# A change to a kernel

A Trainium2 kernel in Tile. Each change is traced through the code before it is run; then its result is given, and at the end why.

## The inputs

From the reference program:

~~~python
D_MODEL = 2048
BATCH = 1
SEQ = 256
DEPTH = 2
HEAD_DIM = 128
FOX_HEADS = 8
FOX_WIDTH = FOX_HEADS * HEAD_DIM
DSA_HEADS = 8
DSA_KV_HEADS = 2
DSA_WIDTH = DSA_HEADS * HEAD_DIM
DSA_KV_WIDTH = DSA_KV_HEADS * HEAD_DIM
IDX_HEADS = 16
IDX_DIM = 64
TOPK_MAX = 256
SSD_HEADS = 32
SSD_HEAD_DIM = 64
SSD_WIDTH = SSD_HEADS * SSD_HEAD_DIM
SSD_GROUPS = 4
SSD_STATE = 128
SSD_CHUNK = 128
CONV_WIDTH = 4
CONV_CH = SSD_WIDTH + 2 * SSD_GROUPS * SSD_STATE
N_BRANCH = 3
Q_BLOCK = 128
ROPE_THETA = 500000.0
ROPE_FRACTION = 4
EPS = 1e-6
SPLIT_SIZES = (
    FOX_WIDTH, FOX_WIDTH, FOX_WIDTH, FOX_HEADS, FOX_WIDTH,
    DSA_WIDTH, DSA_KV_WIDTH, DSA_KV_WIDTH,
    IDX_HEADS * IDX_DIM, IDX_DIM, IDX_HEADS, DSA_WIDTH,
    SSD_WIDTH, CONV_CH, SSD_HEADS,
    N_BRANCH * D_MODEL,
)
N_IN = sum(SPLIT_SIZES)
F32 = jnp.float32
DEPTH_2 = 1
LRU_WIDTH = D_MODEL
LRU_BLOCKS = 16
LRU_BLOCK_DIM = LRU_WIDTH // LRU_BLOCKS
LRU_C = 8.0
CONV_LEFT = 2
N_HEADS = 16
N_KV_HEADS = 4
def setup_inputs(seed=0):
    out = dict(first_inputs(seed))
    for name, value in second_inputs(seed + 1).items():
        if name != "x":
            out[name + "_2"] = value
    return out
def setup_inputs(seed=0):
    import zlib
    import numpy as np
    out = dict(_drawn_inputs(seed))
    spreads = {}
    factors = {'norm_w': 5.233,
     'b_ada': 2.821,
     'fox_q_norm': 8.0,
     'fox_k_norm': 8.0,
     'dsa_q_norm': 8.0,
     'dsa_k_norm': 8.0,
     'conv_b': 8.0,
     'd_skip': 23.384,
     'ssd_norm': 6.535,
     'b_merge': 8.0,
     'norm_pre_w_2': 2.691,
     'lru_b_r_2': 64.0,
     'lru_b_i_2': 64.0,
     'attn_sink_2': 64.0,
     'norm_post_w_2': 26.745,
     'conv_b_2': 6.787}
    for name, (base, spread) in spreads.items():
        noise = np.random.default_rng([zlib.crc32(name.encode()), seed]).standard_normal(out[name].shape)
        drawn = base * np.exp(spread * noise) if base else spread * noise
        out[name] = __import__('jax').numpy.asarray(drawn.astype(out[name].dtype))
    for name, factor in factors.items():
        out[name] = (out[name] * factor).astype(out[name].dtype)
    return out
~~~

## The kernel

This version passes the check below. Parts that the changes do not touch are left out, as marked.

~~~python
import math
from contextlib import ExitStack
import numpy as np
import concourse.bass as bass
import concourse.tile as tile
from concourse import mybir
F32 = mybir.dt.float32
F32R = mybir.dt.float32r
I32 = mybir.dt.int32
AF = mybir.ActivationFunctionType
OP = mybir.AluOpType
AX = mybir.AxisListType
PSUM = bass.MemoryType.PSUM
DRAM = bass.MemoryType.DRAM
T = 256
D = 2048
KT = D // 128
EPS = 1e-6
NEG = -1e30
USED = -3e38
HD = 128
# ... lines 22 to 27 stand in the diff
UL2, GL2, Q2, K2, V2, GA2, ML2, MA2 = 0, 2048, 4096, 6144, 6656, 7168, 9216, 11264
def cols(*spans):
    return list(spans)
def f_item(tag, l, src, spans, kt=KT, row0=0):
    return dict(kind="F", tag=tag, l=l, src=src, spans=spans, kt=kt, row0=row0, ng=kt // 8)
def t_item(tag, l, src, spans):
# ... lines 34 to 39 stand in the diff
    return f_span(c0, n)
def f_span(c0, n):
    return [(c0, c0 + n)]
def spread(items, extra, lo, hi):
    out = list(items[:lo])
    body = items[lo:hi]
    e = 0
    for i, it in enumerate(body):
        out.append(it)
        want = (i + 1) * len(extra) // len(body)
        out.extend(extra[e:want])
        e = want
    out.extend(items[hi:])
# ... lines 53 to 72 stand in the diff
            it.append(t_item(("dq", g), l, w, span(DQ + 512 * g, 512)))
        it.append(t_item(("dkv",), l, w, [(DK, DK + 256), (DV, DV + 256)]))
        for n in range(8):
            it.append(f_item(("dg", n), l, w, span(DG + 128 * n, 128)))
        for n in range(16):
            it.append(f_item(("mg", 2, n), l, w, span(MG + 4096 + 128 * n, 128)))
            it.append(f_item(("o", 2, n), l, "w_o_ssd", span(128 * n, 128)))
        for g in range(2):
            it.append(t_item(("fq", g), l, w, span(FQ + 512 * g, 512)))
        for g in range(2):
            it.append(t_item(("fk", g), l, w, span(FK + 512 * g, 512)))
        for g in range(2):
            it.append(t_item(("fv", g), l, w, span(FV + 512 * g, 512)))
        for n in range(8):
            it.append(f_item(("fg", n), l, w, span(FG + 128 * n, 128)))
        for b, src in ((1, "w_o_dsa"), (0, "w_o_fox")):
            for n in range(16):
                it.append(f_item(("mg", b, n), l, w, span(MG + 2048 * b + 128 * n, 128)))
# ... lines 91 to 97 stand in the diff
    l, w = 2, "w_in_2"
    it = []
    u = [f_item(("ul", n), l, w, span(UL2 + 128 * n, 128)) for n in range(16)]
    it.append(g_item(u[:4]))
    q = [t_item(("q2", g), l, w, span(Q2 + 512 * g, 512)) for g in range(4)]
    q += [t_item(("k2",), l, w, span(K2, 512)), t_item(("v2",), l, w, span(V2, 512))]
    rest = u[4:] + q
    lru = [dict(kind="R", tag=("lru", m), l=l, m=m, ng=1) for m in range(8)]
    g2 = [f_item(("gl", n), l, w, span(GL2 + 128 * n, 128)) for n in range(16)]
    it += u[4:8]
    it += [lru[0]] + u[8:10] + [lru[1]] + u[10:12] + [lru[2]] + u[12:14] + [lru[3]] + u[14:16] + [lru[4]]
    it += [q[0], lru[5], q[1], lru[6], q[2], lru[7]] + q[3:]
    it += g2
    it += [f_item(("ga", n), l, w, span(GA2 + 128 * n, 128)) for n in range(16)]
    for b, src, c0 in ((0, "w_proj_a_2", ML2), (1, "w_proj_b_2", MA2)):
        for n in range(16):
            it.append(f_item(("m2", b, n), l, w, span(c0 + 128 * n, 128)))
            it.append(f_item(("o2", b, n), l, src, span(128 * n, 128)))
    for n in range(16):
        it.append(f_item(("out2", n), l, "w_out_2", span(128 * n, 128)))
    out += it
    return out
def _take(w, spans):
    parts = []
    for a, b in spans:
        parts.append(np.zeros((w.shape[0], b), w.dtype) if a is None else w[:, a:b])
    return parts[0] if len(parts) == 1 else np.concatenate(parts, axis=1)
def pack_weights(inputs, items):
    ng = sum(it["ng"] for it in items)
# ... lines 127 to 133 stand in the diff
        dst = out[j:j + n]
        if kind == "F":
            w = _take(mat(it), it["spans"])
            dst.reshape(n, 128, 8, 128)[:] = w.reshape(n, 8, 128, 128).transpose(0, 2, 1, 3)
        elif kind == "T":
            w = _take(mat(it), it["spans"])
            dst.reshape(n, 128, 2, 512)[:] = w.reshape(n, 2, 128, 512).transpose(0, 2, 1, 3)
        elif kind == "G":
# ... lines 142 to 147 stand in the diff
        elif kind == "R":
            r, i = inputs["lru_w_r_2"][0], inputs["lru_w_i_2"][0]
            d = dst.reshape(128, 2, 4, 128)
            for s in range(2):
                nb = 2 * it["m"] + s
                for q, w in enumerate((r[0, nb], i[0, nb], r[1, nb], i[1, nb])):
# ... lines 154 to 158 left out
LCOLS = dict(nw=16, bada=48, cw=96, cb=24, dsk=16, ssdn=16, bm=48, fqn=1, fkn=1, dqn=1, dkn=1)
# ... lines 160 to 206 left out
def host_arrays(inputs):
    inputs = {k: np.asarray(v) for k, v in inputs.items()}
    xT = np.ascontiguousarray(inputs["x"][0].T.reshape(KT, 128, T))
    return dict(
        ws=pack_weights(inputs, plan()),
        xT=xT,
        c=np.ascontiguousarray(inputs["c"].reshape(D)),
        pos=np.ascontiguousarray(inputs["positions"].reshape(T)),
        lcols=np.stack([layer_cols(inputs, l) for l in range(2)]),
        lrows=np.stack([layer_rows(inputs, l) for l in range(2)]),
        bcols=block_cols(inputs),
        sink=np.ascontiguousarray(inputs["attn_sink_2"].reshape(16)),
        consts=constants(),
    )
WAIT = "wait"
LEAD = 3
RAW = 5
SPLIT = 4
class Side:
    def __init__(self, name, gen):
        self.name, self.gen, self.over = name, gen, False
    def step(self):
# ... lines 229 to 233 left out
def pipeline(stages, n, cost, ready=None):
    for t in range(n + len(stages) - 1):
        while ready is not None and t < n and not ready(t):
            yield WAIT
        for s in reversed(range(len(stages))):
            if 0 <= t - s < n:
# ... lines 240 to 246 stand in the diff
        self.V, self.S, self.G, self.E = nc.vector, nc.scalar, nc.gpsimd, nc.tensor
        pool = lambda name, bufs, **kw: ctx.enter_context(tc.tile_pool(name=name, bufs=bufs, **kw))
        self.pc = pool("const", 1)
        self.pw = pool("weights", 1)
        self.pu = pool("u", 1)
        self.pk = pool("work", 1)
# ... lines 253 to 259 stand in the diff
        return self.pk.tile(list(shape), dtype, name=f"{name}_{self.count}", tag="k1", bufs=K1)
    def k2(self, name, shape=(128, 512), dtype=F32):
        self.count += 1
        return self.pk.tile(list(shape), dtype, name=f"{name}_{self.count}", tag="k2", bufs=K2B)
    def small(self, name, shape, dtype=F32, bufs=8):
        self.count += 1
        return self.pk.tile(list(shape), dtype, name=f"{name}_{self.count}", tag="small", bufs=bufs)
    def mm(self):
        self.count += 1
        return self.ps.tile([128, 512], F32, name=f"mm_{self.count}", tag="mm", bufs=4)
    def bank(self, which, shape=(128, 512)):
        self.count += 1
        return self.ps.tile(list(shape), F32, name=f"{which}_{self.count}", tag=which, bufs=1)
    def const(self, name, shape, dtype=F32):
        return self.pc.tile(list(shape), dtype, name=name)
# ... lines 275 to 282 left out
    def require(self, *names):
        for name in names:
            s = self.named[name]
            n = 0
            while not s.over:
                if s.step() == WAIT:
                    raise RuntimeError(f"{name} waits for a later item")
                n += 1
            if n > 1:
                print(f"require {name}: {n} steps drained")
# ... lines 293 to 308 stand in the diff
        t = self.pw.tile([128, 1024], F32, name=f"raw_{j}", tag="raw", bufs=RAW)
        self.nc.sync.dma_start(t, self.ins["ws"][j])
        self.raw[j] = t
    def prep(self, j):
        if j >= len(self.slots):
            return
        it, gi = self.slots[j]
        raw = self.raw.pop(j)
        if it["kind"] == "A":
            self.ada_row(it, gi, raw)
        else:
            hi = self.pw.tile([128, 1024], F32R, name=f"hi_{j}", tag="hi", bufs=SPLIT)
            lo = self.pw.tile([128, 1024], F32R, name=f"lo_{j}", tag="lo", bufs=SPLIT)
# ... lines 322 to 324 left out
        self.load(j + RAW)
    def run(self):
        items = plan()
        self.slots = [(it, gi) for it in items for gi in range(it["ng"])]
        self.raw, self.hl, self.credit = {}, {}, 0.0
        for j in range(RAW):
            self.load(j)
        self.setup()
        for j in range(LEAD):
# ... lines 334 to 362 stand in the diff
            for kk in range(8):
                k = gi * 8 + kk
                s = slice(kk * 128, kk * 128 + 128)
                self.f_block(ps[0], hi[:, s], lo[:, s], cat(k), k == 0, k == it["kt"] - 1)
        elif kind == "G":
            for kk in range(2):
                k = gi * 2 + kk
                for i in range(4):
                    s = slice(kk * 512 + i * 128, kk * 512 + i * 128 + 128)
                    self.f_block(ps[i], hi[:, s], lo[:, s], cat(k), k == 0, k == KT - 1)
        elif kind == "T":
            for kk in range(2):
                k = gi * 2 + kk
                x = cat(k)
                h, l = hi[:, kk * 512:kk * 512 + 512], lo[:, kk * 512:kk * 512 + 512]
                for t in range(2):
                    xh = x[:, t * 128:t * 128 + 128]
                    xl = x[:, 256 + t * 128:256 + t * 128 + 128]
# ... lines 381 to 395 stand in the diff
        name = tag[0]
        if name in ("o", "out", "o2", "out2"):
            if name == "o":
                self.require({0: "fox", 1: "dsa", 2: "ssd"}[tag[1]] + str(l))
                src = {0: self.yfox, 1: self.ydsa, 2: self.yssd}[tag[1]]
            elif name == "o2":
                self.require(("ya", "yb")[tag[1]])
                src = (self.ya, self.yb)[tag[1]]
            else:
                src = self.mcat
            return lambda k: src[k]
        return lambda k: self.u[:, k]
    def split2(self, cat, z, scale=None):
        hi, lo = cat[:, 0:256], cat[:, 256:512]
# ... lines 410 to 415 left out
    def evac(self, p, name, wide=False):
        t = self.k2(name, (128, 256)) if wide else self.k1(name)
        self.S.copy(t, p[:, 256:512])
        self.V.tensor_add(t, p[:, 0:256], t)
        return t
    def setup(self):
        nc, V, S = self.nc, self.V, self.S
        co, nco = offsets(CONST)
        C = self.const("consts", [128, nco])
        nc.gpsimd.dma_start(C, self.ins["consts"])
        g = lambda k: C[:, co[k][0]:co[k][1]]
        self.ident, self.tri, self.ones = g("ident"), g("tri"), g("ones")
# ... lines 428 to 430 left out
        lo, nlo = offsets(LCOLS)
        ro, nro = offsets(LROWS)
        bo, nbo = offsets(BCOLS)
        self.lc, self.lr = [], []
        for l in range(2):
# ... lines 436 to 439 left out
            src = self.ins["lrows"][l]
# ... lines 441 to 446 left out
        src = self.ins["sink"]
        nc.gpsimd.dma_start(self.sink, bass.AP(tensor=src.tensor, offset=src.offset, ap=[[0, 128], [1, 16]]))
        posi = self.const("posi", [128, 2], I32)
        src = self.ins["pos"]
        nc.gpsimd.dma_start(posi, bass.AP(tensor=src.tensor, offset=src.offset, ap=[[1, 128], [128, 2]]))
        cb = [self.k2(f"cb{i}", (128, 512)) for i in range(4)]
        src = self.ins["c"]
# ... lines 454 to 462 left out
        self.mods = [self.const(f"mods_{l}", [128, 48]) for l in range(2)]
        self.s1 = [self.const(f"s1_{l}", [128, 16]) for l in range(2)]
# ... lines 465 to 472 left out
        for key in ("br", "bi"):
# ... lines 474 to 488 left out
        for quarter in (0.25, 0.0):
# ... lines 490 to 502 left out
            trig.append(o)
        cosv, sinv = trig
        self.rope = {}
        for half, a in ((16, 0), (8, 16)):
            c = self.const(f"ropec{half}", [128, 2, 2 * half])
            s = self.const(f"ropes{half}", [128, 2, 2 * half])
            V.tensor_copy(c[:, :, 0:half], cosv[:, :, a:a + half])
            V.tensor_copy(c[:, :, half:], cosv[:, :, a:a + half])
            V.tensor_scalar(s[:, :, 0:half], sinv[:, :, a:a + half], -1.0, None, op0=OP.mult)
            V.tensor_copy(s[:, :, half:], sinv[:, :, a:a + half])
            self.rope[half] = (c, s)
# ... lines 514 to 525 stand in the diff
        a, b, c = (self.small(f"sp{i}", sh) for i in range(3))
        V.scalar_tensor_tensor(a, z, -1.0, z, op0=OP.mult, op1=OP.max)
        self.S.activation(a, a, AF.Exp, scale=-1.0)
        V.tensor_scalar(b, a, 2.0, None, op0=OP.add)
# ... lines 530 to 534 left out
            V.scalar_tensor_tensor(c, c, 1.0 / d, b, op0=OP.add, op1=OP.mult)
# ... lines 536 to 545 stand in the diff
        V.scalar_tensor_tensor(t, t, -0.5, v, op0=OP.mult, op1=OP.mult)
        V.scalar_tensor_tensor(r, t, 1.5, r, op0=OP.add, op1=OP.mult)
    def rstd_of_stat(self):
        v, r, t = self.k1("ms"), self.k1("rstd"), self.k1("rt")
        self.V.tensor_scalar(v, self.stat, 1.0 / D, EPS, op0=OP.mult, op1=OP.add)
        self.S.activation(t, v, AF.Sqrt)
# ... lines 552 to 564 stand in the diff
                V.tensor_scalar(t, t, self.bc["nw"][:, k:k + 1], None, op0=OP.mult)
# ... lines 566 to 581 stand in the diff
            self.start_block2()
# ... lines 583 to 588 left out
    def finish_mods(self, l, a, b):
        V = self.V
        m = self.mods[l][:, a:b]
        V.tensor_add(m, self.mod4[l][:, 0, a:b], self.mod4[l][:, 1, a:b])
# ... lines 593 to 600 stand in the diff
        cb = c[:, None, :].to_broadcast([128, heads, w])
        a = self.k1("ra", (128, heads, w))
        b = self.k1("rb", (128, heads, w))
        V.tensor_mul(a, x[:, :, 0:w], cb)
        V.tensor_mul(b[:, :, 0:half], x[:, :, half:w], s[:, None, 0:half].to_broadcast([128, heads, half]))
        V.tensor_mul(b[:, :, half:w], x[:, :, 0:half], s[:, None, half:w].to_broadcast([128, heads, half]))
        V.tensor_add(x[:, :, 0:w], a, b)
    def start_layer(self, l):
        self.raw_sz, self.raw_xs, self.raw_b, self.raw_c = {}, {}, {}, {}
        self.iq_tiles, self.dq_tiles = {}, {}
        self.fq_tiles, self.fk_tiles, self.fv_tiles = {}, {}, {}
        self.dgs, self.fgs, self.mgt = {}, {}, {}
        self.yssd, self.ydsa, self.yfox, self.mcat = {}, {}, {}, {}
        self.merged = {}
        self.misc = None
        self.qT, self.fqT, self.fkT = {}, {}, {}
        self.side(f"ssd{l}", self.ssd(l))
    def on_misc(self, l, tag, ps):
        self.misc = self.evac(ps[0], "misc")
    def on_bs(self, l, tag, ps):
        self.raw_b[tag[1]] = self.evac(ps[0], "bsr", True)
    def on_cs(self, l, tag, ps):
        self.raw_c[tag[1]] = self.evac(ps[0], "csr", True)
    def on_xs(self, l, tag, ps):
        self.raw_xs[tag[1]] = self.evac(ps[0], "xsr", True)
    def on_sz(self, l, tag, ps):
        self.raw_sz[tag[1]] = self.evac(ps[0], "szr", True)
    def misc_chain(self, l):
        V, S, E = self.V, self.S, self.E
# ... lines 630 to 690 left out
    def row_bcast(self, r0, n, name):
        t = self.k2(name, (128, n, 256))
        src = self.rows_d
        self.nc.gpsimd.dma_start(t, bass.AP(tensor=src.tensor, offset=src.offset + r0 * 256,
                                            ap=[[0, 128], [256, n], [1, 256]]))
        return t
    def conv(self, l, x, ch):
        V = self.V
        w = lambda j: self.lc[l]["cw"][:, 24 * j + ch:24 * j + ch + 1]
        h = self.k1("h")
        V.tensor_scalar(h, x, w(3), self.lc[l]["cb"][:, ch:ch + 1], op0=OP.mult, op1=OP.add)
        for s in (1, 2, 3):
            V.scalar_tensor_tensor(h[:, s:], x[:, :T - s], w(3 - s), h[:, s:], op0=OP.mult, op1=OP.add)
        return h
    def ssd(self, l):
        V, S, E, G = self.V, self.S, self.E, self.G
        yield from self.misc_chain(l)
        cst, cbm, btok = {}, {}, {}
# ... lines 709 to 727 left out
        def b4(g):
            p = st[g]["p"]
            cbm[g] = self.k1("cbm", (128, 2, 128))
            V.tensor_mul(cbm[g], p[:, 0:2], self.tri[:, None, :].to_broadcast([128, 2, 128]))
            btok[g] = self.k1("btok", (128, 128))
            S.copy(btok[g], p[:, 2])
            cst[g] = st[g]["c"]
            st[g].clear()
        yield from pipeline([b0, b1, b2, b3, b4], 4, 3.6, lambda g: g in self.raw_b and g in self.raw_c)
        w = [dict() for _ in range(16)]
        abc = {}
        ytile, vg = {}, {}
        for n in range(3):
            abc[n] = self.row_bcast(2 * n, 2, "abc")
        def a0(n):
            d = w[n]
            if n + 3 < 16:
                abc[n + 3] = self.row_bcast(2 * n + 6, 2, "abc")
            d["h"] = self.conv(l, self.raw_xs.pop(n), n)
            e = d["E"] = self.k2("E", (128, 2, 2, 128))
            for i in range(2):
                for c in range(2):
                    h = 2 * n + i
                    V.tensor_scalar(e[:, i, c], abc[n][:, i, c * 128:c * 128 + 128], self.acs[:, c, h:h + 1], 0.0,
                                    op0=OP.subtract, op1=OP.min)
        def a1(n):
            d = w[n]
            S.activation(d["E"], d["E"], AF.Exp)
            d["t"] = self.k1("xt")
            S.activation(d["t"], d["h"], AF.Tanh)
            d["ea"] = self.k1("ea", (128, 2, 128))
            S.activation(d["ea"], abc.pop(n)[:, :, 128:256], AF.Exp)
        def a2(n):
            d = w[n]
            g = n // 4
            d["xs"] = self.k1("xs")
            V.scalar_tensor_tensor(d["xs"], d["t"], 1.0, d["h"], op0=OP.add, op1=OP.mult)
            d["M"] = self.k2("M", (128, 2, 2, 128))
            for i in range(2):
                G.tensor_mul(d["M"][:, i], d["E"][:, i], cbm[g])
            G.tensor_mul(d["ea"], d["ea"], cst[g][:, None, 128:256].to_broadcast([128, 2, 128]))
        def a3(n):
            d = w[n]
            p = d["p"] = self.bank("sA", (128, 2, 2, 64))
            for c in range(2):
                E.transpose(p[:, c], d["xs"][:, c * 128:c * 128 + 128], self.ident)
        def a4(n):
            d = w[n]
            xd = d["xd"] = self.k1("xd", (128, 2, 2, 64))
            V.tensor_mul(xd, d["p"], self.dt[:, :, 2 * n:2 * n + 2, None].to_broadcast([128, 2, 2, 64]))
            xe = d["xe"] = self.k1("xe", (128, 2, 64))
            for i in range(2):
                V.tensor_scalar(xe[:, i], xd[:, 0, i], d["E"][:, i, 0, 127:128], None, op0=OP.mult)
            d["ts"] = self.k2("ts", (128, 256))
            S.activation(d["ts"], self.raw_sz[n], AF.Tanh, scale=0.5)
        def a5(n):
            d = w[n]
            p = d["p"] = self.bank("sB", (128, 128))
            E.matmul(p, btok[n // 4], d["xe"].rearrange("p h d -> p (h d)"), start=True, stop=True)
        def a6(n):
            d = w[n]
            d["st"] = self.k1("st", (128, 128))
            S.copy(d["st"], d["p"])
            V.scalar_tensor_tensor(d["ts"], d["ts"], 1.0, self.raw_sz.pop(n), op0=OP.add, op1=OP.mult)
        def a7(n):
            d = w[n]
            p = d["p"] = self.bank("sC", (128, 256))
            for i in range(2):
                r = slice(i * 64, i * 64 + 64)
                E.matmul(p[r, 0:128], d["xd"][:, 0, i], d["M"][:, i, 0], start=True, stop=True, skip_group_check=True)
                E.matmul(p[r, 128:256], d["xd"][:, 1, i], d["M"][:, i, 1], start=True, stop=False, skip_group_check=True)
                E.matmul(p[r, 128:256], d["st"][:, r], d["ea"][:, i], start=False, stop=True, skip_group_check=True)
        def a8(n):
            d = w[n]
            if n % 2 == 0:
                ytile[n // 2] = self.k2("y", (128, 2, 256))
            y = d["y"] = ytile[n // 2][:, n % 2]
            V.scalar_tensor_tensor(y, d["xs"], self.lc[l]["dsk"][:, n:n + 1], d["p"], op0=OP.mult, op1=OP.add)
            V.scalar_tensor_tensor(y, y, 0.5, d["ts"], op0=OP.mult, op1=OP.mult)
            d["sq"] = self.k1("ysq")
# ... lines 808 to 822 stand in the diff
        for g in range(4):
            rg[g], tg[g] = self.k1("rg"), self.k1("tg")
# ... lines 825 to 838 left out
    def attention(self, nh, qT, kT, v, scale, mask, gate, put, causal, sink=None, cost=2.6, tapname=None):
        V, S, E = self.V, self.S, self.E
# ... lines 841 to 843 left out
        def s0(h):
            p = w[h]["p"] = self.bank("sA", (128, W))
            for t, (a, b) in enumerate(parts):
                E.matmul(p[:, a:b], qT(h)[:, t * 128:t * 128 + 128], kT(h)[:, 0:b - a], start=True, stop=True,
                         skip_group_check=True)
        def s1(h):
# ... lines 850 to 878 left out
        def s4(h):
# ... lines 880 to 882 left out
            if causal:
                src = (0, 128, 256)
            else:
                src = (0, 256, 128, 384)
# ... lines 887 to 952 left out
    def index(self, l):
        V, S, E = self.V, self.S, self.E
# ... lines 955 to 957 left out
        for g in range(2):
            while g not in self.iq_tiles:
                yield WAIT
            xs = self.iq_tiles.pop(g)
# ... lines 962 to 972 left out
            def s1(h):
# ... lines 974 to 993 left out
        V.scalar_tensor_tensor(acc, acc, NEG, self.cmask, op0=OP.add, op1=OP.add)
# ... lines 995 to 1007 left out
        self.S.activation(t, g, AF.Tanh, scale=0.5)
        self.V.scalar_tensor_tensor(g, t, 1.0, g, op0=OP.add, op1=OP.mult)
        return g
    def dsa(self, l):
        V, S, E = self.V, self.S, self.E
        c, s = self.rope[16]
        lr, lc = self.lr[l], self.lc[l]
# ... lines 1015 to 1031 left out
        for g in range(2):
            xs = self.dq_tiles.pop(g)
# ... lines 1034 to 1065 left out
    def fox(self, l):
        V, S, E, G = self.V, self.S, self.E, self.G
        lc = self.lc[l]
        qT, kT, rq = {}, {}, {}
        for g in range(2):
            while g not in self.fq_tiles:
                yield WAIT
            xs = self.fq_tiles.pop(g)
# ... lines 1074 to 1082 left out
        for g in range(2):
            while g not in self.fk_tiles:
                yield WAIT
            xs = self.fk_tiles.pop(g)
# ... lines 1087 to 1098 left out
        while 1 not in self.fv_tiles:
# ... lines 1100 to 1136 left out
        V = self.V
# ... lines 1138 to 1157 left out
    def fetch_x(self, k):
        if k < KT:
            self.xin[k] = self.k1("xin")
            self.nc.scalar.dma_start(self.xin[k], self.xsrc[k])
    def on_out(self, l, tag, ps):
        n = tag[1]
        V, p = self.V, ps[0]
# ... lines 1165 to 1171 stand in the diff
        V.scalar_tensor_tensor(x, p[:, 0:256], g, x, op0=OP.mult, op1=OP.add)
        V.scalar_tensor_tensor(x, p[:, 256:512], g, x, op0=OP.mult, op1=OP.add)
        self.x.append(x)
        self.nc.scalar.dma_start(self.xdst[n], x)
        self.square_in(x, n)
        if n == 0:
            self.tap(f"x{l + 1}", x)
        if n == KT - 1:
            self.xsrc = self.xdst
    def start_block2(self):
        self.ul, self.ucat, self.ufull = {}, {}, {}
        self.q2t, self.gl, self.ga = {}, {}, {}
        self.hsum, self.ya, self.yb, self.mcat, self.merged, self.mgt = {}, {}, {}, {}, {}, {}
        self.lru_raw = {}
        self.side("conv2", self.conv2())
        self.side("ya", self.lru())
    def on_ul(self, l, tag, ps):
        self.ul[tag[1]] = self.evac(ps[0], "ul")
    def conv2(self):
        V = self.V
        for n in range(16):
            while n not in self.ul:
                yield WAIT
            x = self.ul.pop(n)
            w = lambda j: self.bc["cw"][:, 16 * j + n:16 * j + n + 1]
            u = self.ufull[n] = self.k1("u2")
            V.tensor_scalar(u, x, w(2), self.bc["cb"][:, n:n + 1], op0=OP.mult, op1=OP.add)
            V.scalar_tensor_tensor(u[:, 2:], x[:, :T - 2], w(0), u[:, 2:], op0=OP.mult, op1=OP.add)
            V.scalar_tensor_tensor(u[:, 1:], x[:, :T - 1], w(1), u[:, 1:], op0=OP.mult, op1=OP.add)
            V.scalar_tensor_tensor(u[:, :T - 1], x[:, 1:], w(3), u[:, :T - 1], op0=OP.mult, op1=OP.add)
            self.ucat[n] = self.k2("ucat", dtype=F32R)
            self.split2(self.ucat[n], u)
            yield 2.0
    def need_R(self, it):
        while any(n not in self.ucat for n in (2 * it["m"], 2 * it["m"] + 1)):
# ... lines 1207 to 1226 stand in the diff
        self.ga[tag[1]] = self.silu2(ps[0], "ga")
    def lru(self):
        V, S, G = self.V, self.S, self.G
        for m in range(8):
            while (2 * m + 1, 1, 1) not in self.lru_raw:
                yield WAIT
# ... lines 1233 to 1241 left out
            for n, d in seqs:
                sq = self.k1("lsq")
# ... lines 1244 to 1302 left out
        while 15 not in self.ga:
# ... lines 1304 to 1316 left out
    def on_out2(self, l, tag, ps):
        n = tag[1]
# ... lines 1319 to 1325 stand in the diff
        self.square_in(o, n)
    def finish(self):
        V = self.V
        r = self.rstd_of_stat()
        for n in range(KT):
            o = self.fin[n]
            V.scalar_tensor_tensor(o, o, self.bc["post"][:, n:n + 1], r, op0=OP.mult, op1=OP.mult)
            V.tensor_add(o, o, self.xin.pop(n))
            self.nc.sync.dma_start(self.out[n], o)
K1 = 32
K2B = 36
def build(nc, tc, ins, out, dbg=None):
    with ExitStack() as ctx:
        k = Kernel(ctx, tc, ins, out, dbg)
        ctx.enter_context(tc.manual_schedule())
        k.run()
def kernel(**inputs):
    import concourse.bacc as bacc
    from concourse.bass_utils import run_bass_kernel_spmd
    nc = bacc.Bacc("TRN2", target_bir_lowering=False, num_devices=1)
    arrays = host_arrays(inputs)
    aps = {n: nc.dram_tensor(f"in_{n}_dram", a.shape, mybir.dt.from_np(a.dtype), kind="ExternalInput").ap()
# ... lines 1348 to 1354 left out
~~~

## The check

Each version is built for the chip and then run in the instruction-level simulator with its race detector on. The run must end, and the outputs must be finite and agree with the reference within bounds. A version can fail by a data race, a semaphore race, a deadlock, NaN or inf, wrong values, a read of memory that it has not written, or a refusal by the build. The simulator fills memory that was never written with NaN and refuses most reads of bytes that still belong to an earlier tile. Tile gives a tile its slot at its first write; tiles of one tag take their slots in the order in which the code first writes them, while other ready work may be reordered; a deadlock over slots is found when the kernel is built.

## Change 1, to the kernel above

~~~diff
--- before.py
+++ after.py
@@ -22,6 +22,7 @@
 QK = HD ** -0.5
 IDX_SCALE = (64 ** -0.5) * (16 ** -0.5)
 THETA = 500000.0
+CHUNKS = (2, 2, 2, 2, 4, 4)
 FQ, FK, FV, FF, FG = 0, 1024, 2048, 3072, 3080
 DQ, DK, DV, IQ, IK, IW, DG = 4104, 5128, 5384, 5640, 6664, 6728, 6744
 SZ, SXBC, SDT, MG = 7768, 9816, 12888, 12920
@@ -34,6 +35,8 @@
     return dict(kind="T", tag=tag, l=l, src=src, spans=spans, kt=KT, row0=0, ng=KT // 2)
 def g_item(items):
     return dict(kind="G", tag=("head",), l=items[0]["l"], items=items, ng=KT // 2)
+def c_item(items, k0, kc):
+    return dict(kind="C", tag=("chunk",), l=items[0]["l"], items=items, k0=k0, kc=kc, ng=1)
 def a_item(l, n):
     return dict(kind="A", tag=("ada", n), l=l, src="w_ada", n=n, ng=2)
 def span(c0, n):
@@ -53,20 +56,31 @@
     return out
 def plan():
     out = []
-    for n in range(KT):
-        out += [a_item(0, n), a_item(0, 16 + n)]
     for l in range(2):
         w = "w_in"
         it = []
-        first = [f_item(("misc",), l, w, [(IK, IK + 64), (SDT, SDT + 32), (IW, IW + 16), (FF, FF + 8), (None, 8)])]
+        misc = f_item(("misc",), l, w, [(IK, IK + 64), (SDT, SDT + 32), (IW, IW + 16), (FF, FF + 8), (None, 8)])
+        pairs = []
         for g in range(4):
-            first.append(f_item(("bs", g), l, w, span(SXBC + 2048 + 128 * g, 128)))
-            first.append(f_item(("cs", g), l, w, span(SXBC + 2560 + 128 * g, 128)))
-        it.append(g_item(first[:4]))
-        it += first[4:]
+            pairs.append((f_item(("bs", g), l, w, span(SXBC + 2048 + 128 * g, 128)),
+                          f_item(("cs", g), l, w, span(SXBC + 2560 + 128 * g, 128))))
         for n in range(16):
-            it.append(f_item(("xs", n), l, w, span(SXBC + 128 * n, 128)))
-            it.append(f_item(("sz", n), l, w, span(SZ + 128 * n, 128)))
+            pairs.append((f_item(("xs", n), l, w, span(SXBC + 128 * n, 128)),
+                          f_item(("sz", n), l, w, span(SZ + 128 * n, 128))))
+        if l == 0:
+            k0, before = 0, []
+            for c, kc in enumerate(CHUNKS):
+                ada = [a_item(0, 16 * h + k) for k in range(k0, k0 + kc) for h in range(2)]
+                out += spread(before, ada, 0, len(before)) if before else ada
+                np_ = 4 // kc
+                before = [c_item([f for pr in pairs[i:i + np_] for f in pr], k0, kc) for i in range(0, 20, np_)]
+                k0 += kc
+            out += before
+            it.append(misc)
+        else:
+            it.append(g_item([misc, pairs[0][0], pairs[0][1], pairs[1][0]]))
+            it.append(pairs[1][1])
+            it += [f for pr in pairs[2:] for f in pr]
         for g in range(2):
             it.append(t_item(("iq", g), l, w, span(IQ + 512 * g, 512)))
         for g in range(2):
@@ -91,7 +105,7 @@
                 it.append(f_item(("o", b, n), l, src, span(128 * n, 128), kt=8))
         if l == 0:
             extra = [a_item(0, 32 + n) for n in range(16)] + [a_item(1, n) for n in range(48)]
-            it = spread(it, extra, 40, len(it))
+            it = spread(it, extra, 1, len(it))
         for n in range(16):
             it.append(f_item(("out", n), l, "w_out", span(128 * n, 128)))
         out += it
@@ -127,7 +141,7 @@
     out = np.empty((ng, 128, 1024), np.float32)
     j = 0
     def mat(it):
-        w = inputs[it["src"]]
+        w = inputs[it.get("src", "w_in")]
         return w[it["l"]] if it["l"] < 2 else w[0]
     for it in items:
         n, kind = it["ng"], it["kind"]
@@ -142,6 +156,11 @@
             for i, f in enumerate(it["items"]):
                 w = _take(mat(f), f["spans"])
                 dst.reshape(n, 128, 2, 4, 128)[:, :, :, i] = w.reshape(n, 2, 128, 128).transpose(0, 2, 1, 3)
+        elif kind == "C":
+            kc, m = it["kc"], len(it["items"])
+            for i, f in enumerate(it["items"]):
+                w = _take(mat(f), f["spans"])[128 * it["k0"]:128 * (it["k0"] + kc)]
+                dst.reshape(128, m, kc, 128)[:, i] = w.reshape(kc, 128, 128).transpose(1, 0, 2)
         elif kind == "A":
             w = mat(it)[:, 128 * it["n"]:128 * it["n"] + 128]
             dst[:] = w.reshape(2, 1024, 128).transpose(0, 2, 1)
@@ -240,7 +259,7 @@
                 stages[s](t - s)
         yield cost
 class Kernel:
-    def __init__(self, ctx, tc, ins, out, dbg=None, rate=3.0):
+    def __init__(self, ctx, tc, ins, out, dbg=None, rate=1.3):
         self.tc, self.nc, self.ins, self.out, self.dbg = tc, tc.nc, ins, out, dbg or {}
         self.rate = rate
         nc = self.nc
@@ -253,7 +272,7 @@
         self.ps = pool("psum", 1, space=PSUM)
         self.pd = pool("dram", 1, space=DRAM)
         self.sides, self.named = [], {}
-        self.pending = []
+        self.pending, self.sums, self.begun = [], {}, set()
         self.count = 0
     def k1(self, name, shape=(128, 256), dtype=F32):
         self.count += 1
@@ -293,16 +312,14 @@
             if s in self.sides:
                 self.sides.remove(s)
     def run_sides(self):
-        self.credit = min(self.credit + self.rate, 2 * self.rate)
+        self.credit = min(self.credit + self.rate, self.rate)
         for s in list(self.sides):
-            while self.credit > 0:
+            if self.credit > 0:
                 r = s.step()
                 if s.over:
                     self.sides.remove(s)
-                    break
-                if r == WAIT:
-                    break
-                self.credit -= r
+                elif r != WAIT:
+                    self.credit -= r
     def load(self, j):
         if j >= len(self.slots):
             return
@@ -334,29 +351,41 @@
             self.prep(j)
         for j, (it, gi) in enumerate(self.slots):
             self.prep(j + LEAD)
-            for f in self.pending:
-                f()
-            self.pending = []
             if it["kind"] != "A":
+                self.flush()
                 if gi == 0:
                     self.begin(it)
                 hi, lo = self.hl.pop(j)
                 self.products(it, gi, hi, lo)
                 if gi == it["ng"] - 1:
-                    self.pending.append(lambda it=it: self.done(it))
+                    self.later(1, lambda it=it: self.done(it))
                 self.run_sides()
-        for f in self.pending:
+        while self.pending:
+            self.flush()
+        self.finish()
+    def later(self, n, f):
+        self.pending.append([n, f])
+    def flush(self):
+        now, rest = [], []
+        for e in self.pending:
+            e[0] -= 1
+            (now if e[0] <= 0 else rest).append(e)
+        self.pending = rest
+        for _, f in now:
             f()
-        self.finish()
     def begin(self, it):
         getattr(self, "need_" + it["kind"], lambda it: None)(it)
-        n = {"F": 1, "T": 2, "G": 4, "R": 0}[it["kind"]]
+        n = {"F": 1, "T": 2, "G": 4, "R": 4, "C": 4 // it.get("kc", 4)}[it["kind"]]
         it["psum"] = [self.mm() for _ in range(n)]
-        tag = (it["items"][0] if it["kind"] == "G" else it)["tag"]
+        tag = (it["items"][0] if it["kind"] in "GC" else it)["tag"]
         it["cat"] = self.operand(it["l"], tag)
     def f_block(self, p, hi, lo, x, first, last):
         self.E.matmul(p, hi, x, start=first, stop=False, skip_group_check=True)
         self.E.matmul(p[:, 256:512], lo, x[:, 0:256], start=False, stop=last, skip_group_check=True)
+    def one_block(self, p, hi, lo, x, first, last):
+        self.E.matmul(p, hi, x[:, 0:256], start=first, stop=False, skip_group_check=True)
+        self.E.matmul(p, hi, x[:, 256:512], start=False, stop=False, skip_group_check=True)
+        self.E.matmul(p, lo, x[:, 0:256], start=False, stop=last, skip_group_check=True)
     def products(self, it, gi, hi, lo):
         kind, cat, ps = it["kind"], it.get("cat"), it["psum"]
         if kind == "F":
@@ -381,15 +410,38 @@
                     self.E.matmul(ps[t], xh, h, start=k == 0, stop=False)
                     self.E.matmul(ps[t], xh, l, start=False, stop=False)
                     self.E.matmul(ps[t], xl, h, start=False, stop=k == KT - 1)
+        elif kind == "C":
+            kc = it["kc"]
+            for i in range(len(it["items"])):
+                for kk in range(kc):
+                    s = slice((i * kc + kk) * 128, (i * kc + kk) * 128 + 128)
+                    self.one_block(ps[i // 2][:, i % 2 * 256:i % 2 * 256 + 256], hi[:, s], lo[:, s], cat(it["k0"] + kk),
+                                   kk == 0, kk == kc - 1)
         elif kind == "R":
             self.lru_products(it, hi, lo)
     def done(self, it):
         if it["kind"] == "G":
             for f, p in zip(it["items"], it["psum"]):
                 self.consume(f["l"], f["tag"], [p])
+        elif it["kind"] == "C":
+            self.add_chunk(it)
         else:
             self.consume(it["l"], it["tag"], it["psum"])
         it["psum"] = None
+    def add_chunk(self, it):
+        for i, p in enumerate(it["psum"]):
+            pair = it["items"][2 * i:2 * i + 2]
+            key = pair[0]["tag"]
+            if it["k0"] == 0:
+                self.sums[key] = self.k2("sum")
+                self.S.copy(self.sums[key], p)
+            else:
+                self.V.tensor_add(self.sums[key], self.sums[key], p)
+            if it["k0"] + it["kc"] == KT:
+                t = self.sums.pop(key)
+                for h, f in enumerate(pair):
+                    {"bs": self.raw_b, "cs": self.raw_c, "xs": self.raw_xs,
+                     "sz": self.raw_sz}[f["tag"][0]][f["tag"][1]] = t[:, 256 * h:256 * h + 256]
     def consume(self, l, tag, ps):
         getattr(self, "on_" + tag[0])(l, tag, ps)
     def operand(self, l, tag):
@@ -514,12 +566,11 @@
         self.zero = self.const("zero", [128, 256])
         V.memset(self.zero, 0.0)
         self.x = [self.k1("x") for _ in range(KT)]
-        self.stat = self.bank("sD", (128, 256))
         for k in range(KT):
             nc.scalar.dma_start(self.x[k], self.ins["xT"][k])
         self.xsrc = self.ins["xT"]
         for k in range(KT):
-            self.square_in(self.x[k], k)
+            self.square_in(self.x[k], k, True)
     def softplus(self, out, z, n):
         V = self.V
         sh = [128, n]
@@ -536,10 +587,21 @@
         V.scalar_tensor_tensor(c, c, 1.0, a, op0=OP.add, op1=OP.mult)
         V.tensor_scalar(b, z, 0.0, None, op0=OP.max)
         V.scalar_tensor_tensor(out, c, 2.0, b, op0=OP.mult, op1=OP.add)
-    def square_in(self, z, k):
+    def square_in(self, z, k, now=False):
         sq = self.k1("sq")
         self.S.activation(sq, z, AF.Square)
-        self.E.matmul(self.stat, self.ones, sq, start=k == 0, stop=k == KT - 1)
+        def add():
+            if k == 0:
+                self.sqsum = sq
+            else:
+                self.V.tensor_add(self.sqsum, self.sqsum, sq)
+            if k == KT - 1:
+                self.stat = self.bank("sD", (128, 256))
+                self.E.matmul(self.stat, self.ones, self.sqsum, start=True, stop=True)
+        if now or k == KT - 1:
+            add()
+        else:
+            self.later(1, add)
     def newton(self, r, v, t):
         V = self.V
         V.tensor_mul(t, r, r)
@@ -552,13 +614,14 @@
         self.V.reciprocal(r, t)
         self.newton(r, v, t)
         return r
-    def make_u(self, l):
+    def make_u(self, l, k0, k1):
         V = self.V
-        r = self.rstd_of_stat()
-        self.u = self.pu.tile([128, KT, 512], F32R, name=f"u{l}", tag="u")
-        for k in range(KT):
+        if k0 == 0:
+            self.rstd = self.rstd_of_stat()
+            self.u = self.pu.tile([128, KT, 512], F32R, name=f"u{l}", tag="u")
+        for k in range(k0, k1):
             t = self.k1("ut")
-            V.tensor_mul(t, self.x[k], r)
+            V.tensor_mul(t, self.x[k], self.rstd)
             if l < 2:
                 V.tensor_scalar(t, t, self.s1[l][:, k:k + 1], self.mods[l][:, k:k + 1], op0=OP.mult, op1=OP.add)
             else:
@@ -566,16 +629,22 @@
             if k == 0:
                 self.tap(f"u{l}", t)
             self.split2(self.u[:, k], t)
-        if l < 2 or True:
-            self.x = None
+        if k1 == KT:
+            self.x = self.rstd = None
+    def need_C(self, it):
+        k0, kc = it["k0"], it["kc"]
+        if k0 not in self.begun:
+            self.begun.add(k0)
+            if k0 == 0:
+                self.start_layer(0)
+            self.finish_mods(0, k0, k0 + kc)
+            self.finish_mods(0, 16 + k0, 16 + k0 + kc)
+            self.make_u(0, k0, k0 + kc)
     def need_G(self, it):
         l = it["l"]
-        if l == 0:
-            self.finish_mods(0, 0, 32)
         if l == 1:
             self.finish_mods(1, 0, 48)
-        self.make_u(l)
-        self.layer = l
+        self.make_u(l, 0, KT)
         if l < 2:
             self.start_layer(l)
         else:
@@ -593,8 +662,10 @@
         for q in (2, 3):
             V.tensor_add(m, m, self.mod4[l][:, q, a:b])
         V.tensor_add(m, m, self.lc[l]["bada"][:, a:b])
-        if a == 0:
-            V.scalar_tensor_tensor(self.s1[l], self.mods[l][:, 16:32], 1.0, self.lc[l]["nw"], op0=OP.add, op1=OP.mult)
+        a, b = max(a, 16), min(b, 32)
+        if a < b:
+            V.scalar_tensor_tensor(self.s1[l][:, a - 16:b - 16], self.mods[l][:, a:b], 1.0,
+                                   self.lc[l]["nw"][:, a - 16:b - 16], op0=OP.add, op1=OP.mult)
     def do_rope(self, x, half, heads, c, s):
         V = self.V
         w = 2 * half
@@ -808,15 +879,18 @@
             S.activation(d["sq"], y, AF.Square)
         def a9(n):
             d = w[n]
-            if n % 4 == 0:
+            if n % 4:
+                G.tensor_add(d["sq"], d["sq"], w[n - 1]["sq"])
+                w[n - 1].clear()
+            if n % 4 == 3:
                 self.gstat = self.bank("sD", (128, 256))
-            E.matmul(self.gstat, self.ones, d["sq"], start=n % 4 == 0, stop=n % 4 == 3)
+                E.matmul(self.gstat, self.ones, d["sq"], start=True, stop=True)
         def a10(n):
             if n % 4 == 3:
                 g = n // 4
                 vg[g] = self.k1("vg")
                 V.tensor_scalar(vg[g], self.gstat, 1.0 / 512, EPS, op0=OP.mult, op1=OP.add)
-            w[n].clear()
+                w[n].clear()
         yield from pipeline([a0, a1, a2, a3, a4, a5, a6, a7, a8, a9, a10], 16, 5.0,
                             lambda n: n in self.raw_sz and n in self.raw_xs)
         rg, tg = {}, {}
@@ -1165,7 +1239,6 @@
         self.fetch_x(n + 4)
         if n == 0:
             self.x = []
-            self.stat = self.bank("sD", (128, 256))
             self.xdst = self.pd.tile([KT, 128, T], F32, name=f"x_d{l}")
         x = self.xin.pop(n)
         g = self.mods[l][:, 32 + n:33 + n]
@@ -1207,20 +1280,20 @@
             assert self.named["conv2"].step() != WAIT
     def lru_products(self, it, hi, lo):
         for s in range(2):
-            n = 2 * it["m"] + s
-            cat = self.ucat.pop(n)
+            cat = self.ucat.pop(2 * it["m"] + s)
+            for q in range(4):
+                i = s * 4 + q
+                c = slice(i * 128, i * 128 + 128)
+                self.one_block(it["psum"][i // 2][:, i % 2 * 256:i % 2 * 256 + 256], hi[:, c], lo[:, c], cat, True, True)
+    def on_lru(self, l, tag, ps):
+        for s in range(2):
+            n = 2 * tag[1] + s
             for d in range(2):
                 for q in range(2):
                     i = s * 4 + d * 2 + q
-                    c = slice(i * 128, i * 128 + 128)
-                    p = self.mm()
-                    self.f_block(p, hi[:, c], lo[:, c], cat, True, True)
-                    z = self.evac(p, "rz")
+                    z = self.lru_raw[n, d, q] = self.k1("rz")
                     b = self.bc["br" if q == 0 else "bi"][:, 16 * d + n:16 * d + n + 1]
-                    self.S.activation(z, z, AF.Tanh, scale=0.5, bias=b)
-                    self.lru_raw[n, d, q] = z
-    def on_lru(self, l, tag, ps):
-        pass
+                    self.S.activation(z, ps[i // 2][:, i % 2 * 256:i % 2 * 256 + 256], AF.Tanh, scale=0.5, bias=b)
     def on_gl(self, l, tag, ps):
         self.gl[tag[1]] = self.silu2(ps[0], "gl")
     def on_ga(self, l, tag, ps):
@@ -1319,7 +1392,6 @@
         if n == 0:
             self.fin = []
             self.xin = {}
-            self.stat = self.bank("sD", (128, 256))
         o = self.evac(ps[0], "fin", True)
         self.fin.append(o)
         self.fetch_x(n)
~~~

### Trace

1. Hunks in order.
 - `CHUNKS`, `c_item`: new item kind "C".
 - `plan`: layer 0's bs/cs/xs/sz become chunk items with `a_item(0, 0..31)` spread among them; then misc; the other extras from index 1.
 - `pack_weights`: C layout.
 - `rate` 3.0 to 1.3; `sums`, `begun`.
 - `run_sides`: at most one step per side per slot, credit capped at 1.3.
 - `later`/`flush`; A slots no longer flush.
 - `begin`: PSUM counts, R=4, C=`4 // kc`.
 - `one_block`, C products, `add_chunk`: 20 k2 tiles "sum".
 - `square_in`: sums on Vector, one matmul, bank sD taken late.
 - `make_u`, `need_C`, `finish_mods`: partial ranges.
 - `a9`/`a10`: GpSimd sum of `sq`.
 - `on_out`/`on_out2`: the sD line removed.
 - R products into four mm tiles; `on_lru` reads them.

2. Packing. Chunk c=0: kc=2, np_=2, 4 items, so `dst.reshape(128, 4, 2, 128)`, and block (i,kk) sits at `(i*kc+kk)*128`, which is what `products` slices. For kc=4, m=2: 8 blocks again. The sum of `CHUNKS` is 16, so the last has k0=12 and 12+4 == KT. Layout agrees.

3. Does a start flag destroy a sibling sum in the same bank? The Trainium skill says a first matmul clears the written-bits of the whole 2 KiB bank in its quadrants, not the data. In C, i=0 runs all kk into columns 0:256 before i=1 starts at 256:512. The first half never accumulates again, so its data stands. R uses one K tile per group, `True, True`, in the same sequence. Closed.

4. Are mods ready for each chunk? Ada items for (k0..k0+kc) and both h are spread into the previous chunk's list; `want` ends at `len(extra)`, so all precede the next chunk's first C item, and `prep(j + LEAD)` runs earlier still. `need_C` at k0=2: `finish_mods(0,2,4)` gives a=16, b=4, no s1; `finish_mods(0,18,20)` writes s1[2:4]. `make_u(0,2,4)` reads mods 2:4 and s1 2:4. At l=1, (0,48) gives 16:32. Closed.

5. Is `stat` complete at `rstd_of_stat`? In setup `now=True`, so k=15 issues the matmul. For out: on_out(14) runs in a flush and appends add14, which runs at the next slot, before item 15's later `done`. `add` for 15 is immediate. `rest` is assigned before the calls, so nested appends survive. After out2 the loop `while self.pending` drains before `finish`. Closed.

6. `a9`: tick order is reversed stages, so a10(n-1) runs before a9(n) clears `w[n-1]`. At n=3, `sq` holds the sum of four and one matmul with start and stop follows; GpSimd touches SBUF only. Closed.

7. mm tag, 4 buffers: `self.flush()` precedes `begin`, so an item's consumer is written before the next item's tiles are first written. R takes all four and the next F waits for `on_lru`, already issued. Legal.

8. Tag k2, 36 slots, unchanged. What is live in layer 0? placeholder Formerly xs/sz came four slots per pair at rate 3.0, 12 credits against cost 5.0, so ssd nearly kept pace. Now 16 xs/sz tiles are live before ssd's main pipeline starts.

9. Run its ticks, stages reversed. At tick 7: sums 14 (a6 has popped 0 and 1), abc 4, E of n=4..7: 4, M of n=1..5: 5, ts of n=0..3: 4. That is 31. Tick 5: 16+4+4+4+2=30. Tick 8: 13+17+1 y = 31. The pipeline alone leaves 5 of 36.

10. What else holds k2 then? After misc come iq (2 items of 8 slots), dq (2), dkv, dg (8 items of 2 slots), then mg and `("o", 2, 0)`, whose operand calls `require("ssd0")`. From misc to the end of dkv is 2+16+16+8=42 slots, about 55 credits. The b pipeline takes 8 steps of 3.6, 28.8, after misc_chain, whose cost is left out. So at most about five main ticks can run by then. iq and dq results are [128,512] per t: 2 KiB, four tiles for iq and four for dq.

11. Can `index` or `dsa` free them first? ssd is first in `sides`; credit is at most 1.3, and a step of 3.6 or 5.0 leaves it negative, so `if self.credit > 0` fails for any later side. `index` starves unless misc_chain's steps are cheap; dq tiles are popped only in `dsa`. Then `require` steps ssd alone. So through the peak, eight tiles of iq/dq stay: 31+8=39 against 36, dkv extra.

12. The handlers `on_iq`/`on_dq` are left out; 2 KiB results fit only k2 among the work helpers printed (k1 is 1 KiB), yet that is an inference. Slot release: ts, M and E of later ticks would wait for iq/dq tiles whose readers come after ssd in code and behind further first writes of tag k2. Reordering could release M0 and sum0 earlier, since a5..a7 of n=0 need no new k2 tile. That softens the count, but `tc.manual_schedule()` suggests that code order is kept, where Vector's next write sits in front of a6.

13. Layer 1, briefly: raw xs and sz are separate k2 tiles, and ssd lags three to four pairs at rate 1.3; near pair 13 at tick 10 the live set is 3+9+17+2=31. It is tight too. In block 2 each `on_lru` writes 8 k1 tiles of 32 while `lru` steps at the lower rate; its costs are left out.

14. Weighing: numerics, PSUM groups and ordering close. The remaining fault is k2 demand above 36 in layer 0, caused by early sums with a starved drain. It would be met at build as a cycle over slots. The unseen handlers leave doubt. Forecast: a slot deadlock is somewhat more likely than a pass.

Verdict before the run: it deadlocks (chance of passing: 42 in 100).

### Result

The version deadlocked.

~~~text
DeadlockException: Deadlock detected!
Tile dkv_301_4421 (needed by I-4422, InstTensorCopy from kernel.py::1019) is waiting for a slot of tag 'k2' of pool 'work' (bufs=36); all of that tag's slots are held by E_284_4178, E_293_4283, E_300_4360, M_295_4344, abc_281_4169, abc_282_4171, abc_291_4276, abc_298_4353, cb0_1_100, cb1_2_101, cb2_3_102, cb3_4_103, dq_273_4055, dq_274_4057, dq_285_4235, dq_286_4237, iq_233_3657, iq_234_3659, iq_254_3869, iq_255_3871, sum_65_484, sum_66_486, sum_69_520, sum_70_522, sum_73_566, sum_74_568, sum_77_600, sum_78_602, sum_81_636, sum_82_638, sum_85_680, sum_86_682, sum_89_716, sum_90_718, sum_93_762 [cut]
Tile raw_199_4472 (needed by I-4473, InstDMACopy from kernel.py::327) is waiting for a slot of tag 'raw' of pool 'weights' (bufs=5); all of that tag's slots are held by raw_194_4328, raw_195_4369, raw_196_4387, raw_197_4403, raw_198_4419.
If the tiles on a line above must be live at the same time, raise bufs= for their tag or give some of them another tag.
  line 1422, in kernel: with tile.TileContext(nc) as tc:
~~~

## Trying a fix

Steps 8 to 11 found it: iq and dq tiles pile onto sums while `ssd0` lags, so `dkv_301` finds all 36 k2 slots held; `cb0` to `cb3` add four uncounted. Repair: drain `ssd` before iq; bound layer 1's backlog and `lru`'s, which share the starved pacing.

~~~diff
--- before.py
+++ after.py
@@ -376,4 +376,9 @@
     def begin(self, it):
         getattr(self, "need_" + it["kind"], lambda it: None)(it)
+        if it["tag"] == ("iq", 0):
+            self.require(f"ssd{it['l']}")
+        if it["tag"][0] == "xs":
+            while len(self.raw_xs) > 2 and self.named[f"ssd{it['l']}"].step() != WAIT:
+                pass
         n = {"F": 1, "T": 2, "G": 4, "R": 4, "C": 4 // it.get("kc", 4)}[it["kind"]]
         it["psum"] = [self.mm() for _ in range(n)]
@@ -1279,4 +1284,6 @@
         while any(n not in self.ucat for n in (2 * it["m"], 2 * it["m"] + 1)):
             assert self.named["conv2"].step() != WAIT
+        while self.named["ya"].step() != WAIT:
+            pass
     def lru_products(self, it, hi, lo):
         for s in range(2):
~~~

With no iq or dq tile live, the layer 0 pipeline peaks at the first write of `y` in tick 8: 14 sums, 4 abc, 4 E, 5 M, 4 ts, 1 y and 4 cb, exactly 36. That leaves no slack. Afterwards the likely 16 outputs of `ssd`, with cb, iq, dq and dkv, leave about six slots for the left-out body of `index`; a second k2 deadlock there is the main risk. SBUF totals stay unchanged. Chance of passing: 62 in 100.

The patched version passed the check.

The pass confirms that draining `ssd` before iq, together with the other two bounds, removes the slot deadlock; the patched version was not run on a chip. It cures the fault and keeps the early chunks. It gives up the overlap of the rest of `ssd` with iq and later items. The drains at `xs` and of `ya` were not tested alone, and the latter rests on the left-out body of `lru`. Lowering k2 demand inside `ssd` is another place to mend.

## Why change 1 failed

The deciding rule is the message's own: tiles of one tag that must be live at the same time need as many `bufs`, or another tag. The names `E_284`, `E_293` and `E_300` put ssd at its third tick, so no `a6` had been traced and no xs/sz `sum` had been freed. `raw_199` likely follows from the same stall.

Before the change, xs and sz arrived pair by pair at rate 3.0, and `run_sides` could take several steps in one slot. That kept the backlog of raw tiles small and left credit for the later sides.

On a chip. The build stops while the instructions are being ordered, so no program exists and nothing reaches a chip.

The trace in hindsight. Steps 8 and 11 decided it, and these points of theirs hold: 16 early `sum` tiles, and `index` starved behind ssd. Step 10's list of other holders left out the four `cb` tiles, although `cb = [self.k2(...)` is printed. The pool therefore filled at ssd's third tick, with 24 pipeline tiles plus 8 plus 4, not at the later ticks of step 9. Step 11's total of 39 leaves out the same four tiles. Step 9's line that the pipeline alone leaves 5 of 36 is also false: at the first write of `y` in tick 8 the pipeline holds 32, since `ts` of n=0 is still live, so it leaves 4, and none with the `cb` tiles. Step 12's k2 guess for iq/dq is settled; its order-keeping guess is only made likely. It expected `ts`, `M` or `E` to be the tile that waits, where `dkv` was. Step 13's doubts about layer 1 and `lru` stay open for the failing version: its build stopped first, and the patched version bounds both backlogs, so its pass does not show whether either would have failed alone.

To carry over. When a change creates all of a consumer's inputs early in a shared Tile tag and slows that consumer, list every tile of the tag live at each later first write, setup tiles such as `cb` included, and compare the sum with bufs.
